# Full-height matmuls for the value term of the RWKV chunk recurrence, with the U half of the UV tile cleared first

A Trainium2 kernel in Tile, reviewed for correctness before it was run.

## The reference

~~~python
import math
import jax, jax.numpy as jnp
from jax import lax
import numpy as np
D_MODEL = 1024
BATCH = 1
SEQ = 128
DEPTH = 1
DEC_BATCH = 1
DEC_SEQ = 512
PAST_LEN = 128
F32 = jnp.float32
GRID_W = 64
DA_HEADS = 4
DA_HEAD_DIM = 64
DA_WIDTH = DA_HEADS * 2 * DA_HEAD_DIM
ROPE_PAIRS_PER_AXIS = DA_HEAD_DIM // 4
ROPE_BASE = 10000.0
Q_BLOCK = 128
RW_HEADS = 8
RW_HEAD_DIM = 64
RW_WIDTH = RW_HEADS * RW_HEAD_DIM
DECAY_LORA = 64
AAA_LORA = 64
GATE_LORA = 128
RW_COLS = 3 * RW_WIDTH + DECAY_LORA + AAA_LORA + GATE_LORA
RW_LNX_EPS = 64e-5
N_IN = 3 * DA_WIDTH + RW_COLS + 2 * D_MODEL
D_FF = 2816
CONV_W = 3
LN_EPS = 1e-5
ALPHA = (2.0 * DEPTH) ** 0.25
BETA = (8.0 * DEPTH) ** -0.25
kernel_name = 'hybrid_diffattn_birwkv7_prefix_dit_step'
def layer_norm(x, g, b, eps=LN_EPS):
    xf = x.astype(F32)
    mu = jnp.mean(xf, -1, keepdims=True)
    var = jnp.mean(jnp.square(xf - mu), -1, keepdims=True)
    return ((xf - mu) * lax.rsqrt(var + eps) * g + b).astype(x.dtype)
def rms_norm(x, g, eps=LN_EPS):
    xf = x.astype(F32)
    return (xf * lax.rsqrt(jnp.mean(jnp.square(xf), -1, keepdims=True) + eps) * g).astype(x.dtype)
def centred_taps(x):
    xp = jnp.pad(x, ((0, 0), (1, 1), (0, 0)))
    return xp[:, :-2], xp[:, 2:]
def axial_rope_tables(n):
    rows = n // GRID_W
    row = jnp.repeat(jnp.arange(rows, dtype=F32), GRID_W)
    col = jnp.tile(jnp.arange(GRID_W, dtype=F32), rows)
    inv = ROPE_BASE ** (-jnp.arange(ROPE_PAIRS_PER_AXIS, dtype=F32) / ROPE_PAIRS_PER_AXIS)
    ang = jnp.concatenate([row[:, None] * inv, col[:, None] * inv], -1)
    return jnp.cos(ang), jnp.sin(ang)
def apply_rope(x, cos, sin):
    half = x.shape[-1] // 2
    c = cos[None, :, None, None, :]
    s = sin[None, :, None, None, :]
    xf = x.astype(F32)
    x1, x2 = xf[..., :half], xf[..., half:]
    return jnp.concatenate([x1 * c - x2 * s, x2 * c + x1 * s], -1).astype(x.dtype)
def diff_attention(q, k, v, lam):
    B, Tq, H, _, d = q.shape
    nb = Tq // Q_BLOCK
    qb = jnp.moveaxis(q.reshape(B, nb, Q_BLOCK, H, 2, d), 1, 0)
    scale = d ** -0.5
    def block(qblk):
        s = jnp.einsum('bqhmd,bkhmd->bmhqk', qblk, k).astype(F32) * scale
        pr = jax.nn.softmax(s, axis=-1)
        a = pr[:, 0] - lam * pr[:, 1]
        return jnp.einsum('bhqk,bkhe->bqhe', a.astype(v.dtype), v)
    o = lax.map(block, qb)
    return jnp.moveaxis(o, 0, 1).reshape(B, Tq, H, 2 * d)
def rwkv7_scan(s0, r, w, k, v, a, b, reverse):
    xs = tuple(jnp.moveaxis(t.astype(F32), 1, 0) for t in (r, w, k, v, a, b))
    def step(S, inp):
        r_t, w_t, k_t, v_t, a_t, b_t = inp
        sa = jnp.einsum('bhvk,bhk->bhv', S, a_t)
        S = S * w_t[:, :, None, :] + sa[..., None] * b_t[:, :, None, :] + v_t[..., None] * k_t[:, :, None, :]
        return S, jnp.einsum('bhvk,bhk->bhv', S, r_t)
    s_final, ys = lax.scan(step, s0.astype(F32), xs, reverse=reverse)
    return jnp.moveaxis(ys, 0, 1), s_final
def trunk_layer(x, mod, p, layer, ctx=None):
    B, T, _ = x.shape
    sh1, sc1, g1, sh2, sc2, g2 = jnp.split(mod, 6, axis=-1)
    h = x * (1 + sc1) + sh1
    proj = h @ p['w_in']
    q, k, v, rw, gates = jnp.split(proj, [DA_WIDTH, 2 * DA_WIDTH, 3 * DA_WIDTH, 3 * DA_WIDTH + RW_COLS], axis=-1)
    q = q.reshape(B, T, DA_HEADS, 2, DA_HEAD_DIM)
    k = k.reshape(B, T, DA_HEADS, 2, DA_HEAD_DIM)
    v = v.reshape(B, T, DA_HEADS, 2 * DA_HEAD_DIM)
    lam_init = 0.8 - 0.6 * math.exp(-0.3 * layer)
    lq = p['da_lambda'].astype(F32)
    lam = jnp.exp(jnp.sum(lq[0] * lq[1])) - jnp.exp(jnp.sum(lq[2] * lq[3])) + lam_init
    if ctx is None:
        o_att = diff_attention(q, k, v, lam)
    else:
        k_ctx, v_ctx, s_ctx = ctx
        cos, sin = axial_rope_tables(T)
        keys = jnp.concatenate([apply_rope(k, cos, sin), k_ctx.astype(k.dtype)], axis=1)
        vals = jnp.concatenate([v, v_ctx.astype(v.dtype)], axis=1)
        o_att = diff_attention(apply_rope(q, cos, sin), keys, vals, lam)
    o_att = (rms_norm(o_att, p['da_subln_g']) * (1 - lam_init)).reshape(B, T, DA_WIDTH)
    prev, nxt = centred_taps(rw)
    mu = p['rw_mu']
    rw = rw + mu[0] * (prev - rw) + mu[1] * (nxt - rw)
    r, kr, vr, w_lo, a_lo, g_lo = jnp.split(
        rw, [RW_WIDTH, 2 * RW_WIDTH, 3 * RW_WIDTH, 3 * RW_WIDTH + DECAY_LORA, 3 * RW_WIDTH + DECAY_LORA + AAA_LORA], axis=-1)
    def heads(t):
        return t.reshape(B, T, RW_HEADS, RW_HEAD_DIM)
    r_h, v_h = heads(r), heads(vr)
    kk = heads((kr * p['rw_k_k']).astype(F32))
    kk = kk / jnp.maximum(jnp.sqrt(jnp.sum(kk * kk, -1, keepdims=True)), 1e-12)
    ys, bonus, states = [], [], []
    for d in range(2):
        w = -jax.nn.softplus(-(p['rw_w0'][d] + jnp.tanh(w_lo) @ p['rw_w_up'][d])) - 0.5
        decay = jnp.exp(-jnp.exp(w.astype(F32)))
        a = jax.nn.sigmoid(p['rw_a0'][d] + a_lo @ p['rw_a_up'][d])
        k_eff = heads(kr * (1 + (a - 1) * p['rw_k_a']))
        a_h = heads(a).astype(F32)
        if ctx is None:
            s0 = jnp.zeros((B, RW_HEADS, RW_HEAD_DIM, RW_HEAD_DIM), F32)
        else:
            s0 = s_ctx[:, d]
        y_d, s_d = rwkv7_scan(s0, r_h, heads(decay), k_eff, v_h, -kk, kk * a_h, reverse=(d == 1))
        ys.append(y_d)
        states.append(s_d)
        bonus.append(jnp.sum(r_h.astype(F32) * k_eff.astype(F32) * p['rw_r_k'], -1, keepdims=True))
    y_rw = layer_norm(ys[0] + ys[1], p['rw_lnx_g'].reshape(RW_HEADS, RW_HEAD_DIM),
                      p['rw_lnx_b'].reshape(RW_HEADS, RW_HEAD_DIM), eps=RW_LNX_EPS)
    y_rw = (y_rw + (bonus[0] + bonus[1]) * v_h.astype(F32)).reshape(B, T, RW_WIDTH).astype(x.dtype)
    g_rw = jax.nn.sigmoid(g_lo) @ p['rw_g_up']
    o_rw = (y_rw * g_rw) @ p['w_o_rwkv']
    ga, gb = jnp.split(jax.nn.sigmoid(gates), 2, axis=-1)
    mix = (ga * (o_att @ p['w_o_attn']) + gb * o_rw) @ p['w_out']
    x = layer_norm(ALPHA * x + g1 * mix, p['ln1_g'], p['ln1_b'])
    h = x * (1 + sc2) + sh2
    u, val = jnp.split(h @ p['w_up'], 2, axis=-1)
    prev, nxt = centred_taps(u)
    cw = p['conv_w']
    u = prev * cw[0] + u * cw[1] + nxt * cw[2] + p['conv_b']
    f = (jax.nn.gelu(u) * val) @ p['w_down']
    x = layer_norm(ALPHA * x + g2 * f, p['ln2_g'], p['ln2_b'])
    new_ctx = (k, v, jnp.stack(states, axis=1)) if ctx is None else None
    return x, new_ctx
def setup_inputs(seed: int = 0) -> dict:
    key = jax.random.key(seed)
    ks = iter(jax.random.split(key, 48))
    def nrm(shape, scale):
        return scale * jax.random.normal(next(ks), shape, F32)
    L = DEPTH
    D = D_MODEL
    return {
        'x_prompt': nrm((BATCH, SEQ, D), 1.0),
        'x_sample': nrm((DEC_BATCH, DEC_SEQ, D), 1.0),
        'cache_k': nrm((DEC_BATCH, L, PAST_LEN, DA_HEADS, 2, DA_HEAD_DIM), 1.0),
        'cache_v': nrm((DEC_BATCH, L, PAST_LEN, DA_HEADS, 2 * DA_HEAD_DIM), 1.0),
        'state_rwkv': nrm((DEC_BATCH, L, 2, RW_HEADS, RW_HEAD_DIM, RW_HEAD_DIM), 0.1),
        'c': nrm((DEC_BATCH, D), 1.0),
        'c_ctx': nrm((D,), 1.0),
        'w_ada': nrm((L, D, 6 * D), D ** -0.5),
        'b_ada': nrm((L, 6 * D), 0.02),
        'w_in': nrm((L, D, N_IN), D ** -0.5),
        'rw_mu': jax.random.uniform(next(ks), (L, 2, RW_COLS), F32, 0.0, 0.5),
        'rw_w0': nrm((L, 2, RW_WIDTH), 0.5),
        'rw_w_up': nrm((L, 2, DECAY_LORA, RW_WIDTH), 0.5 * DECAY_LORA ** -0.5),
        'rw_a0': nrm((L, 2, RW_WIDTH), 0.3),
        'rw_a_up': nrm((L, 2, AAA_LORA, RW_WIDTH), AAA_LORA ** -0.5),
        'rw_g_up': nrm((L, GATE_LORA, RW_WIDTH), GATE_LORA ** -0.5),
        'rw_k_k': 0.85 + nrm((L, RW_WIDTH), 0.05),
        'rw_k_a': 1.0 + nrm((L, RW_WIDTH), 0.05),
        'rw_r_k': nrm((L, RW_HEADS, RW_HEAD_DIM), 0.1),
        'rw_lnx_g': 1.0 + nrm((L, RW_WIDTH), 0.05),
        'rw_lnx_b': nrm((L, RW_WIDTH), 0.02),
        'da_lambda': nrm((L, 4, DA_HEAD_DIM), 0.1),
        'da_subln_g': 1.0 + nrm((L, 2 * DA_HEAD_DIM), 0.05),
        'w_o_attn': nrm((L, DA_WIDTH, D), DA_WIDTH ** -0.5),
        'w_o_rwkv': nrm((L, RW_WIDTH, D), RW_WIDTH ** -0.5),
        'w_out': nrm((L, D, D), BETA * D ** -0.5),
        'ln1_g': 1.0 + nrm((L, D), 0.05),
        'ln1_b': nrm((L, D), 0.02),
        'w_up': nrm((L, D, 2 * D_FF), D ** -0.5),
        'conv_w': nrm((L, CONV_W, D_FF), CONV_W ** -0.5),
        'conv_b': nrm((L, D_FF), 0.02),
        'w_down': nrm((L, D_FF, D), BETA * D_FF ** -0.5),
        'ln2_g': 1.0 + nrm((L, D), 0.05),
        'ln2_b': nrm((L, D), 0.02),
    }
def reference(x_prompt, x_sample, cache_k, cache_v, state_rwkv, c, c_ctx, w_ada, b_ada, w_in,
              rw_mu, rw_w0, rw_w_up, rw_a0, rw_a_up, rw_g_up, rw_k_k, rw_k_a, rw_r_k,
              rw_lnx_g, rw_lnx_b, da_lambda, da_subln_g, w_o_attn, w_o_rwkv, w_out,
              ln1_g, ln1_b, w_up, conv_w, conv_b, w_down, ln2_g, ln2_b):
    y_prompt = x_prompt
    y_sample = x_sample
    new_k, new_v, new_s = [], [], []
    for l in range(DEPTH):
        p = {
            'w_in': w_in[l], 'rw_mu': rw_mu[l], 'rw_w0': rw_w0[l], 'rw_w_up': rw_w_up[l],
            'rw_a0': rw_a0[l], 'rw_a_up': rw_a_up[l], 'rw_g_up': rw_g_up[l], 'rw_k_k': rw_k_k[l],
            'rw_k_a': rw_k_a[l], 'rw_r_k': rw_r_k[l], 'rw_lnx_g': rw_lnx_g[l], 'rw_lnx_b': rw_lnx_b[l],
            'da_lambda': da_lambda[l], 'da_subln_g': da_subln_g[l], 'w_o_attn': w_o_attn[l],
            'w_o_rwkv': w_o_rwkv[l], 'w_out': w_out[l], 'ln1_g': ln1_g[l], 'ln1_b': ln1_b[l],
            'w_up': w_up[l], 'conv_w': conv_w[l], 'conv_b': conv_b[l], 'w_down': w_down[l],
            'ln2_g': ln2_g[l], 'ln2_b': ln2_b[l],
        }
        mod_ctx = (jax.nn.silu(c_ctx) @ w_ada[l] + b_ada[l])[None, None, :]
        mod_lat = (jax.nn.silu(c) @ w_ada[l] + b_ada[l])[:, None, :]
        y_prompt, ctx_l = trunk_layer(y_prompt, mod_ctx, p, l)
        new_k.append(ctx_l[0])
        new_v.append(ctx_l[1])
        new_s.append(ctx_l[2])
        y_sample, _ = trunk_layer(y_sample, mod_lat, p, l,
                                  ctx=(cache_k[:, l], cache_v[:, l], state_rwkv[:, l]))
    return (y_prompt, y_sample, jnp.stack(new_k, axis=1), jnp.stack(new_v, axis=1), jnp.stack(new_s, axis=1))
_drawn_inputs = setup_inputs
def setup_inputs(seed=0):
    import zlib
    import numpy as np
    out = dict(_drawn_inputs(seed))
    spreads = {}
    factors = {'state_rwkv': 8.0,
     'rw_lnx_g': 8.0,
     'rw_lnx_b': 48.707,
     'da_lambda': 2.856,
     'da_subln_g': 8.0,
     'ln1_b': 2.996,
     'conv_b': 8.0,
     'ln2_b': 2.844}
    for name, (base, spread) in spreads.items():
        noise = np.random.default_rng([zlib.crc32(name.encode()), seed]).standard_normal(out[name].shape)
        drawn = base * np.exp(spread * noise) if base else spread * noise
        out[name] = __import__('jax').numpy.asarray(drawn.astype(out[name].dtype))
    for name, factor in factors.items():
        out[name] = (out[name] * factor).astype(out[name].dtype)
    return out
~~~

## The kernel before

This version failed with a data race:

~~~text
PsumBankConflict: PSUM bank conflict (core 0): PE WRITE(ps_ch_1802) and the earlier PE WRITE(ps_ch_1802) both use PSUM bank 5, partitions 0-31, and nothing orders them: the earlier instruction is PE instruction #990 and engine PE is only synchronized with PE instructions through #980. PSUM collision: two Tensor Engine matmuls from different row tiles (stationary operands at SBUF partitions 64 and 0, tiling mode 64x64) write the same PSUM bank quadrant (partitions 0-63 and 0-63) without ordering. The PE array runs different row tiles of one tiling mode concurrently; on trn2 this is NRT error 1004 (PSUM_COLLISION) at 4 or more fp32 columns per matmul and silently wrong sums at 1-2 columns. Order the two with a semaphore wait, or put them on different banks. (neuron-cc's scheduler fences such pairs, in a pass concourse does not run; Tile serializes the accesses to each PSUM bank.)
Prior Instruction I-1805 :  PE Matmult out=[dt.float32@ps_ch_1802_set+64:[[512, 64], [1, 64]]] in=[dt.float32@UV_1333_set+165056:[[2560, 64], [1, 64]], dt.float32@MS_1120_set+330112:[[5120, 64], [1, 64]]] start_tensor_calc=False stop_tensor_calc=False tile_size=(64, 64) tile_position=(64, 0) 
Current Instruction I-1807 :  PE Matmult out=[dt.float32@ps_ch_1802_set:[[512, 64], [1, 64]]] in=[dt.float32@ST_1789_set+128:[[1280, 64], [1, 64]], dt.float32@AR0_926_set+256:[[1280, 64], [1, 64]]] start_tensor_calc=False stop_tensor_calc=False tile_size=(64, 64) tile_position=(0, 0) 
~~~

Parts that the change does not touch are left out, as marked.

~~~python
import math
from contextlib import ExitStack
import numpy as np
import concourse.bass as bass
import concourse.tile as tile
from concourse import mybir
from concourse.masks import make_identity
from concourse._compat import with_exitstack
F32 = mybir.dt.float32
F32R = mybir.dt.float32r
AF = mybir.ActivationFunctionType
ALU = mybir.AluOpType
AX = mybir.AxisListType
PSUM = bass.MemoryType.PSUM
P = 128
TP, TS, T = 128, 512, 640
D = 1024
KB = D // P
DFF = 2816
NJ = DFF // P
ALPHA = 2.0 ** 0.25
LN_EPS = 1e-5
LNX_EPS = 64e-5
LAM_INIT = 0.8 - 0.6 * math.exp(-0.3 * 0)
HALF = T // 2
NCH = 10
CH = 64
FH = 1
QSB = 3
PINL = 0
LATE = (0, 0, 0, 0)
HJ, HR = 99, 6
TA = 0
FILLS = (1, 5, 0, 3, 5)
GROUPS = (5, 5, 5, 7)
XQ, XB, SB, GB = (), 2, 4, 7
ULO = ()
EX = (2, 5)
USM = (0, 1, 2, 3)
GLP = 0
FP = 0
UPB = 1
RXA = 1
TJS = 5
BD = ((1,1),(2,1),(3,1),(4,0),(4,1))
KV = ()
KS = ()
MQ = 0
PRE = 'gvggg'
RNB = ((0, 5),)
ADB = 8
AD = (0, 4, 8, 12, 16, 18, 18, 18, 18)
EVA = (1,2,3)
EVZ = (1, 3)
TP_ = (2,)
TPZ = (2,)
LOP = (0,3)
LOZ = (2,3)
EH = math.exp(-0.5)
@with_exitstack
def tile_layer(ctx, tc, x_prompt, x_sample, cache_k, cache_v, state_rwkv, c, c_ctx, w_ada, b_ada, w_in,
# ... lines 62 to 66 left out
    def chain(prev, bi):
        if prev is not None:
            tc.add_manual_dep(bi.ins, prev.ins.name,
# ... lines 70 to 72 left out
    const = ctx.enter_context(tc.tile_pool(name="const", bufs=1))
    wpool = ctx.enter_context(tc.tile_pool(name="wpool", bufs=2))
    psD = ctx.enter_context(tc.tile_pool(name="psD", bufs=2, space=PSUM))
    ident = const.tile([P, P], F32, name="ident")
    make_identity(nc, ident)
    mhalf = const.tile([P, 1], F32, name="mhalf")
    nc.gpsimd.memset(mhalf, -0.5)
    vecs0 = [("cc", c_ctx, 8), ("c", c, 8), ("bsh", b_ada[0:D], 8), ("bsc", b_ada[D:2 * D], 8)]
    vecs1 = [("mu0", rw_mu, 28), ("w0", rw_w0, 8), ("a0", rw_a0, 8), ("kk", rw_k_k, 4),
             ("ka", rw_k_a, 4), ("rk", rw_r_k, 4), ("lxg", rw_lnx_g, 4), ("lxb", rw_lnx_b, 4), ("sub", da_subln_g, 1),
# ... lines 83 to 90 left out
    vT = const.tile([P, 288], F32, name="vT")
    def load_vecs(lst, base, pool, queue, **kw):
        tl = pool.tile([P, P], F32, name=f"vrow{base}", **kw)
# ... lines 94 to 99 left out
    def turn_vecs(tl, r, base, pool, **kw):
        ps = pool.tile([P, 512], F32, name="ps_v", **kw)
# ... lines 102 to 105 left out
    s32 = const.tile([P, KB, 32], F32, name="s32")
    sil = const.tile([P, 2 * KB], F32, name="sil")
    modT = const.tile([P, 48, 2], F32, name="modT")
    mod_dram = tc.dram_tile([2, 6 * D], F32, name="mod_dram")
    def ada_steps(c0, n, load, ps, small):
# ... lines 111 to 113 left out
        def step(kb):
            wa = load(w_ada[kb * P:(kb + 1) * P, c0:c0 + n])
            if bank[0] is None:
                bank[0] = psD.tile([P, 512], F32, name="ps_d")
# ... lines 118 to 123 left out
        def finish():
# ... lines 125 to 131 left out
            ps2 = psD.tile([P, 512], F32, name="ps_d")
# ... lines 133 to 139 left out
    def ada_pool(pool, n, bufs):
        def load(src):
            wa = pool.tile([P, n], F32, name="wa", tag="wa", bufs=bufs)
            nc.sync.dma_start(out=wa, in_=src)
            return wa
        return load, lambda nm: pool.tile([P, 512], F32, name=nm, tag=nm, bufs=1)
    def mod(vec_i, kb, v):
        return modT[:, vec_i * 8 + kb, v:v + 1]
    SLAB = 4
    pin = tc.keep_in_program_order
    def load_w(src, kb, ncol=P, lo_eng=None, pin=lambda i: i):
        slabs = []
        for s0 in range(0, kb, SLAB):
            n = min(SLAB, kb - s0)
            ws = wpool.tile([P, n, ncol], F32, name="ws", tag="ws", bufs=3)
            pin(nc.sync.dma_start(out=ws, in_=src[s0 * P:(s0 + n) * P, :].rearrange("(k p) n -> p k n", p=P)))
            wh = wpool.tile([P, n, ncol], F32R, name="wh", tag="wh", bufs=3)
            wl = wpool.tile([P, n, ncol], F32R, name="wl", tag="wl", bufs=3)
# ... lines 158 to 169 left out
    def dense_steps(slabs, kb, xh, xl, evac, extra=0, new=None):
        pss = [None, None]
        for s0, n, wh, wl in slabs:
            for hf in range(2):
                sl = slice(hf * (HALF + extra), extra + (hf + 1) * HALF)
                if s0 == 0:
                    pss[hf] = new() if new else psD.tile([P, 512], F32, name="ps_d")
# ... lines 177 to 192 left out
    dv = const.tile([P, 14 + 8 + 8 + 4 + 4 + 4 + 1], F32, name="dv")
# ... lines 194 to 199 left out
    hpool = h_ctx.enter_context(tc.tile_pool(name="hpool", bufs=1, side="right"))
    hh = hpool.tile([P, KB, 2 + T], F32R, name="hh")
    hl = hpool.tile([P, KB, 2 + T], F32R, name="hl")
    def project_in(w, evac, scale=1.0, new=None):
        def ev(hf, pd):
            if hf == 0:
                ev.bs = const.tile([P, 2], F32, name="bs", tag="bs", bufs=2)
# ... lines 207 to 212 left out
    W_RW = 1536
    psR = mixin.enter_context(tc.tile_pool(name="psR", bufs=1, space=PSUM))
    def bank(pool, tag, bufs=1):
        return pool.tile([P, 512], F32, name="ps_" + tag, tag=tag, bufs=bufs)
    cb = mixin.enter_context(tc.tile_pool(name="cb", bufs=1))
    mk = cb.tile([P, 2, P], F32, name="mk")
    nc.sync.dma_start(out=mk, in_=masks.rearrange("d p n -> p d n"))
    bl = cb.tile([P, 2, P], F32, name="bl")
    nc.sync.dma_start(out=bl, in_=blocks.rearrange("d p n -> p d n"))
    bones, cmat = bl[:, 0, :], bl[:, 1, :]
    scm = cb.tile([P, NCH, 65], mybir.dt.bfloat16, name="scm")
    nc.gpsimd.memset(scm, 1.0)
    nc.gpsimd.memset(scm[:, :, 0:1], 0.0)
    raw = [cb.tile([P, 644], F32, name=f"raw{i}") for i in range(2)]
    for rt in raw:
        nc.gpsimd.memset(rt, 0.0)
    lw, xw, xa = (cb.tile([P, T], F32R, name=n_) for n_ in ("lw", "xw", "xa"))
    sg = cb.tile([P, T], F32, name="sg")
    with tc.tile_pool(name="start", bufs=1) as sp, tc.tile_pool(name="psS", bufs=2, space=PSUM) as psS:
        xts = [sp.tile([P, 5, 256], F32, name=f"xt{q}") for q in range(4)]
        wst = [sp.tile([P, SLAB, P], F32, name=f"wst{q}") for q in range(4)]
        shb = sp.tile([P, 512], F32, name="shb")
        sh = sp.tile([P, KB, 32], F32, name="sh")
        shh, shl = (sp.tile([P, KB, 32], F32R, name=n_) for n_ in ("shh", "shl"))
        v0 = load_vecs(vecs0, 256, sp, nc.scalar)
        wfh, wfl = (sp.tile([P, KB, 4, P], F32R, name=n_) for n_ in ("wfh", "wfl"))
        wab = [sp.tile([P, KB, 256], F32, name=f"wa{q}") for q in range(6)]
# ... lines 240 to 248 left out
        def ada1(ps, was, turned, dst, bias):
# ... lines 250 to 257 left out
            adas = sp.tile([P, n * P], F32, name="adas", tag=f"adas{n}", bufs=2 if n == 1 else 1)
# ... lines 259 to 275 left out
        nc.vector.memset(s32, 0.0)
        cv = vec("cc", 0, 16)
        nc.scalar.activation(out=sil, in_=cv, func=AF.Tanh, scale=0.5)
        nc.vector.tensor_scalar(out=sil, in0=sil, scalar1=0.5, scalar2=0.5, op0=ALU.mult, op1=ALU.add)
# ... lines 280 to 282 left out
        pss = [[psD.tile([P, 512], F32, name="ps_d") for _ in range(2)], [bank(psR, "m", 2) for _ in range(2)]]
        for q in range(4):
# ... lines 285 to 288 left out
            ps = psS.tile([P, 512], F32, name="ps_ada", tag="ada")
# ... lines 290 to 309 left out
        ps, ps2 = (psS.tile([P, 512], F32, name="ps_ada", tag="ada") for _ in range(2))
# ... lines 311 to 315 left out
        ps = psS.tile([P, 512], F32, name="ps_ada", tag="ada")
# ... lines 317 to 322 left out
        ps = psS.tile([P, 512], F32, name="ps_ada", tag="ada")
        for b in range(4):
            pq(nc.tensor.transpose(out=ps[:, b * 32:(b + 1) * 32], in_=shb[0:32, b * P:(b + 1) * P], identity=ident[0:32, 0:32]))
        bias0 = cb.tile([P, 4, 2], F32, name="bias0")
# ... lines 327 to 340 left out
        firsts = [[psD.tile([P, 512], F32, name="ps_d") for _ in range(2)], [bank(psR, "m", 2) for _ in range(2)]]
# ... lines 342 to 344 left out
    def token_shift(blk, out, pool, first=None, new=None):
# ... lines 346 to 356 left out
        tmp = pool.tile([P, 650], F32, name="shtmp", tag="f", bufs=FB)[:, 0:642]
# ... lines 358 to 362 left out
    psX = mixin.enter_context(tc.tile_pool(name="psX", bufs=2, space=PSUM))
    nx = [0]
    def newx():
        nx[0] += 1
        return (lambda: psD.tile([P, 512], F32, name="ps_d")) if nx[0] % 2 == 0 else lambda: psX.tile([P, 512], F32, name="ps_x", tag="x")
# ... lines 368 to 391 left out
    FB = 8
    rp = rwctx.enter_context(tc.tile_pool(name="rp", bufs=1, reuse_waits="tile"))
    def ft(name, w=T):
        return rp.tile([P, 650], F32, name=name, tag="f", bufs=FB)[:, 0:w]
# ... lines 396 to 408 left out
    R = [dict() for _ in range(4)]
    def rw_a(i):
        cs = slice(i * P, (i + 1) * P)
        upw = cb.tile([P, 2, P], F32, name="upw", tag="upw", bufs=1)
        nc.sync.dma_start(out=upw[0:64], in_=rw_w_up[:, :, cs].rearrange("d k n -> k d n"))
        nc.sync.dma_start(out=upw[64:128], in_=rw_a_up[:, :, cs].rearrange("d k n -> k d n"))
        ups_ = rp.tile([P, 2, 2, P], F32R, name="ups", tag="ups", bufs=UPB)
# ... lines 416 to 419 left out
        gup = cb.tile([P, P], F32, name="gup", tag="gup", bufs=2)
        nc.sync.dma_start(out=gup, in_=rw_g_up[:, cs])
        st_in = cb.tile([64, 2, 2, 64], F32, name="st_in", tag="st_in", bufs=2)
        for d in range(2):
            nc.sync.dma_start(out=st_in[:, d], in_=state_rwkv[d, 2 * i:2 * i + 2].rearrange("h v k -> v h k"))
        r, kr = (rp.tile([P, T], F32, name=n_, tag="rk", bufs=2) for n_ in ("r", "kr"))
        v = rp.tile([P, T], F32, name="v", tag="v", bufs=2)
# ... lines 427 to 432 left out
    def rsqrt_heads(x, op, floor):
# ... lines 434 to 436 left out
        rn = rp.tile([P, 5, 2], F32, name="rn", tag="rn", bufs=2)
# ... lines 438 to 451 left out
    PE_ = [nc.vector if ch == "v" else nc.gpsimd for ch in PRE]
    def rw_b(i):
# ... lines 454 to 465 left out
        AR = [rp.tile([P, NCH, 2, CH], F32, name=f"AR{d}", tag=f"ar{d}", bufs=2) for d in range(2)]
        BK = [rp.tile([P, NCH, 2, CH], F32, name=f"BK{d}", tag="bk", bufs=2) for d in range(2)]
        gs = rp.tile([P, 2, 12], F32, name="gs", tag="gs", bufs=2)
# ... lines 469 to 471 left out
        for d in range(2):
            ld = rp.tile([P, NCH, 65], F32, name="ld", tag="f", bufs=FB)
# ... lines 474 to 489 left out
            E = ld
# ... lines 491 to 494 left out
            tm = rp.tile([P, NCH], F32, name="tm", tag="tm", bufs=2)
# ... lines 496 to 504 left out
            md = rp.tile([P, NCH], F32, name="md", tag="md", bufs=2)
# ... lines 506 to 509 left out
            big = rp.tile([P, NCH, 65], F32, name="big", tag="f", bufs=FB)
# ... lines 511 to 518 left out
            PE_[1].tensor_tensor(out=AR[d][:, :, 0, rev], in0=kk3, in1=big[:, :, exc], op=ALU.mult)
            PE_[2].tensor_tensor(out=AR[d][:, :, 1, :], in0=r3, in1=big[:, :, inc], op=ALU.mult)
            yield 1
            nb = BK[d][:, :, 0, rev]
            nc.vector.scalar_tensor_tensor(out=nb, in0=ta.rearrange("p (c s) -> p c s", s=CH), scalar=1.0, in1=kk3, op0=ALU.add, op1=ALU.mult)
            yield 1
            nc.vector.scalar_tensor_tensor(out=nb, in0=nb, scalar=-0.5, in1=inv, op0=ALU.mult, op1=ALU.mult)
            yield 1
            nc.vector.tensor_scalar(out=ta, in0=ta, scalar1=hka[:, i:i + 1], scalar2=hka1[:, i:i + 1], op0=ALU.mult, op1=ALU.add)
            kf = ta
            PE_[3].tensor_tensor(out=kf, in0=kr, in1=ta, op=ALU.mult)
            yield 1
            kfs.append(kf)
            nc.vector.tensor_tensor(out=BK[d][:, :, 1, rev], in0=kf.rearrange("p (c s) -> p c s", s=CH), in1=inv, op=ALU.mult)
            yield 1
        nc.scalar.activation(out=gs, in_=gs, func=AF.Exp)
        bon = kfs[0]
        PE_[4].tensor_tensor(out=bon, in0=kfs[0], in1=kfs[1], op=ALU.add)
        nc.vector.scalar_tensor_tensor(out=bon, in0=bon, scalar=vec("rk", i), in1=r, op0=ALU.mult, op1=ALU.mult)
        vrev = ft("vrev")
        nc.scalar.copy(out=vrev.rearrange("p (c s) -> p c s", s=CH), in_=v.rearrange("p (c s) -> p c s", s=CH)[:, :, ::-1])
        R[i].update(AR=AR, BK=BK, gs=gs, bon=bon, vrev=vrev)
        yield 1
    def rw_c(i):
        AR, BK, v, vrev = (R[i][k] for k in ("AR", "BK", "v", "vrev"))
        MS = rp.tile([P, 4 * NCH, P], F32, name="MS", tag="ms")
        for j in range(5):
            pss = [bank(psR, "m", 2), bank(psR, "ch", 2)]
            prev = None
            for q in range(4):
                d, cc = (4 * j + q) // NCH, (4 * j + q) % NCH
                for e in range(2):
                    hs = slice(64 * e, 64 * e + 64)
                    prev = chain(prev, pq(nc.tensor.matmul(pss[e][:, q * P:(q + 1) * P], BK[d][hs, cc, :, :], AR[d][hs, cc, :, :], start=True, stop=True)))
            pull(4)
            d0, d1 = 4 * j // NCH, (4 * j + 3) // NCH
            for e, ps in enumerate(pss):
                q0 = e * 20 + 4 * j
                if d0 == d1:
                    nc.vector.tensor_tensor(out=MS[:, q0:q0 + 4, :], in0=ps.rearrange("p (c s) -> p c s", s=P),
                                            in1=mk[:, d0:d0 + 1, :].broadcast_to([P, 4, P]), op=ALU.mult)
                else:
                    nc.vector.tensor_tensor(out=MS[:, q0:q0 + 4, :].rearrange("p (d c) s -> p d c s", d=2),
                                            in0=ps.rearrange("p (d c s) -> p d c s", d=2, s=P),
                                            in1=mk.unsqueeze(2).broadcast_to([P, 2, 2, P]), op=ALU.mult)
        R[i].update(MS=MS)
    def rw_d(i):
        BK, v, vrev = (R[i][k] for k in ("BK", "v", "vrev"))
        UV = rp.tile([P, 2, 2, NCH, CH], F32, name="UV", tag="uv")
        R[i].update(UV=UV)
        for d, src in ((0, v), (1, vrev)):
            for p0, n in ((0, 4), (4, 1)):
                ps = bank(psR, "m", 2)
                for q in range(n):
                    pq(nc.tensor.transpose(out=ps[:, q * P:(q + 1) * P], in_=src[:, (p0 + q) * P:(p0 + q + 1) * P], identity=ident))
                for par in range(2):
                    nc.scalar.copy(
                        out=UV[64:128, :, d, 2 * p0 + par:2 * (p0 + n):2, :].rearrange("p e c s -> p c e s"),
                        in_=ps[64 * par:64 * par + 64, 0:n * P].rearrange("p (c e s) -> p c e s", e=2, s=CH))
                yield 1
        BT = rp.tile([P, 2 * NCH, P], F32, name="BT", tag="bt")
        R[i].update(BT=BT)
        for g in range(5):
            ps = bank(psR, "m", 2)
            for q in range(4):
                dc = g * 4 + q
                pq(nc.tensor.transpose(out=ps[:, q * P:(q + 1) * P], in_=BK[dc // NCH][:, dc % NCH, :, :], identity=ident))
            nc.scalar.copy(out=BT[:, g * 4:g * 4 + 4, :], in_=ps.rearrange("p (c s) -> p c s", s=P))
            yield 1
        R[i].update(d_in=1)
    def rw_i(i):
        MS = R[i]["MS"]
        X = rp.tile([104, 32, 32], F32, name="X", tag="st")
        tmp = rp.tile([104, 256], F32, name="tmpx", tag="tmpx")
        nc.gpsimd.memset(X[32:64], 0.0)
        prev = None
        for y in range(2):
            ps = bank(psR, "m", 2).rearrange("p (t s) -> p t s", s=32)
            for t in range(16):
                for b in range(2):
                    rows = slice(32 * b, 32 * b + 32)
                    prev = chain(prev, pq(nc.tensor.matmul(ps[64 * b:64 * b + 40, t, :], MS[rows, :, 32 * b + 16 * y + t], ident[rows, rows], start=True, stop=True)))
                if t % 8 == 7:
                    pull(6)
            for b in range(2):
                (nc.scalar.copy if b else nc.vector.tensor_copy)(out=X[64 * b:64 * b + 40, 16 * y:16 * y + 16, :], in_=ps[64 * b:64 * b + 40])
        Xf = X.rearrange("p t s -> p (t s)")
        nc.vector.memset(Xf[:, ::33], 1.0)
        for j in range(1, 31):
            n = 31 - j
            tv = tmp[:, 0:j * n].rearrange("p (t r) -> p t r", r=j)
            nc.vector.tensor_tensor(out=tv, in0=X[:, j:j + 1, 0:j].broadcast_to([104, n, j]),
                                    in1=X[:, j + 1:32, j:j + 1].broadcast_to([104, n, j]), op=ALU.mult)
            nc.vector.tensor_tensor(out=X[:, j + 1:32, 0:j], in0=X[:, j + 1:32, 0:j], in1=tv, op=ALU.add)
            side()
            pull(3)
        while "d_in" not in R[i]:
            side()
            pull(4)
        for y in (1, 0):
            ps = bank(psR, "m", 2)
            for u in (3, 2, 1, 0):
                c0 = 128 * (4 * y + u)
                prev = chain(prev, pq(nc.tensor.transpose(out=ps[:, 104 * u:104 * u + 104], in_=Xf[:, c0:c0 + 128], identity=ident[0:104, 0:104])))
            for q in range(4):
                for b in range(2):
                    t0 = 32 * b + 16 * y + q
                    (nc.scalar.copy if b else nc.vector.tensor_copy)(
                        out=MS[32 * b:32 * b + 32, :, t0:t0 + 13:4],
                        in_=ps[32 * q:32 * q + 32, 0:416].rearrange("p (u r) -> p r u", u=4)[:, 64 * b:64 * b + 40, :])
        pull(24)
    def rw_m(i):
        AR, BT, UV, gs, st_in, MS = (R[i][k] for k in ("AR", "BT", "UV", "gs", "st_in", "MS"))
        Y11 = rp.tile([32, 40, 32], F32, name="Y11", tag="bk", bufs=2)
        nc.vector.transpose(out=Y11, in_=MS[0:32, :, 0:32])
        pull(10)
        Vt = rp.tile([64, 40, 32], F32, name="Vt", tag="bk", bufs=2)
        ps = bank(psR, "m", 2)
        for ix in range(40):
            g, sl = ix % 4, ix // 4
            pq(nc.tensor.matmul(ps[32 * g:32 * g + 32, sl * 32:sl * 32 + 32], MS[0:32, ix, 32:64], Y11[:, ix, :], start=True, stop=True))
        for g in range(4):
            (nc.scalar.copy if g % 2 else nc.vector.tensor_copy)(
                out=Vt[32:64, g::4, :], in_=ps[32 * g:32 * g + 32, 0:320].rearrange("p (c s) -> p c s", s=32))
        pull(10)
        ps = bank(psR, "m", 2)
        for ix in range(40):
            g, sl = ix % 4, ix // 4
            pq(nc.tensor.matmul(ps[32 * g:32 * g + 32, sl * 32:sl * 32 + 32], Vt[32:64, ix, :], MS[32:64, ix, 32:64], start=True, stop=True))
        for g in range(4):
            (nc.scalar.copy if g % 2 else nc.vector.tensor_copy)(
                out=MS[0:32, g::4, 32:64], in_=ps[32 * g:32 * g + 32, 0:320].rearrange("p (c s) -> p c s", s=32))
        ST = rp.tile([P, 2, NCH, CH], F32, name="ST", tag="st")
        ps = bank(psR, "m", 2)
        for d in range(2):
            pq(nc.tensor.transpose(out=ps[:, d * 64:d * 64 + 64], in_=st_in[:, d, :, :], identity=ident[0:64, 0:64]))
            nc.vector.tensor_scalar(out=ST[:, d, 2 if d == 0 else 9, :], in0=ps[:, d * 64:d * 64 + 64],
                                    scalar1=gs[:, d, 10:11], scalar2=None, op0=ALU.mult)
        pull(6)
        FS = rp.tile([P, 2, CH], F32, name="FS", tag="fs")
        UVf = UV.rearrange("p e d c s -> p e (d c) s")
        def gap(n):
            side()
            pull(n)
        def begin(ins, state):
            ps = bank(psR, "ch", 2)
            for k, (d, cc) in enumerate(ins):
                for e in range(2):
                    ix = e * 20 + d * NCH + cc
                    pq(nc.tensor.matmul(ps[64 * e:64 * e + 64, k * 64:k * 64 + 64], MS[64:128, ix, 0:64], UV[64:128, e, d, cc, :],
                                        start=k == 0, stop=k == 1 and not state))
            return ps
        def step(ps, ins, rs, state, last, then):
            r1, pu, pst = (ps[:, 128 * q:128 * q + 128] for q in range(3))
            if state:
                for k, (d, cc) in enumerate(ins):
                    for e in range(2):
                        pq(nc.tensor.matmul(r1[64 * e:64 * e + 64, k * 64:k * 64 + 64], AR[d][64 * e:64 * e + 64, cc, 0, :],
                                            ST[64 * e:64 * e + 64, d, cc, :], start=False, stop=k == 1))
            R1 = rp.tile([64, 2, 2, CH], F32, name="R1", tag="r1", bufs=2)
            for e in range(2):
                (nc.scalar.copy if e else nc.vector.tensor_copy)(out=R1[:, e], in_=r1[64 * e:64 * e + 64, :].rearrange("p (k s) -> p k s", s=CH))
            gap(8)
            for k, (d, cc) in enumerate(ins):
                for e in range(2):
                    ix = e * 20 + d * NCH + cc
                    pq(nc.tensor.matmul(pu[64 * e:64 * e + 64, k * 64:k * 64 + 64], MS[0:64, ix, 0:64], R1[:, e, k, :], start=True, stop=True))
            for e in range(2):
                (nc.scalar.copy if e else nc.vector.tensor_copy)(
                    out=UVf[0:64, e, rs, :], in_=pu[64 * e:64 * e + 64, :].rearrange("p (k s) -> p k s", s=CH))
            if last is None:
                return None
            gap(6)
            for k, (d, cc) in enumerate(ins):
                for e in range(2):
                    pq(nc.tensor.matmul(pst[64 * e:64 * e + 64, k * 64:k * 64 + 64], BT[:, d * NCH + cc, 64 * e:64 * e + 64],
                                        UV[:, e, d, cc, :], start=True, stop=True))
            for k, (d, cc) in enumerate(ins):
                dst = FS[:, d, :] if last else ST[:, d, cc + 1 - 2 * d, :]
                src = pst[:, k * 64:k * 64 + 64]
                g = gs[:, d, cc:cc + 1]
                if not state:
                    nc.vector.tensor_scalar(out=dst, in0=src, scalar1=g, scalar2=None, op0=ALU.mult)
                else:
                    S0g = rp.tile([P, CH], F32, name="S0g", tag="s0g", bufs=3)
                    nc.scalar.activation(out=S0g, in_=ST[:, d, cc, :], func=AF.Copy, scale=g)
                    nc.vector.scalar_tensor_tensor(out=dst, in0=src, scalar=g, in1=S0g, op0=ALU.mult, op1=ALU.add)
            nxt = begin(*then) if then else None
            gap(8)
            return nxt
        need(i, "v_in")
        steps = []
        for s in range(8):
            steps.append(([(0, 2 + s), (1, 9 - s)], slice(2 + s, 20 - s, 17 - 2 * s), True, None if s == 7 else False))
            if s < 2:
                steps.append(([(0, s), (1, 1 - s)], slice(s, 12 - s, 11 - 2 * s), s == 1, s == 1))
        ps = begin(steps[0][0], steps[0][2])
        for n, st in enumerate(steps):
            ps = step(ps, *st, (steps[n + 1][0], steps[n + 1][2]) if n + 1 < len(steps) else None)
        ps = bank(psR, "m", 2)
        fo = rp.tile([64, 2, P], F32, name="fo", tag="tmpx")
# ... lines 720 to 722 left out
        for d in range(2):
            nc.sync.dma_start(out=new_s[d, 2 * i:2 * i + 2].rearrange("e v k -> v e k"), in_=fo[:, d, :].rearrange("p (e k) -> p e k", e=2))
        R[i].update(UV=UV, ST=ST)
    def rw_e(i):
        AR, MS, UV, ST = (R[i][k] for k in ("AR", "MS", "UV", "ST"))
        y = ft("y")
        for c0, n in ((0, 2), (2, 8)):
            ps = bank(psR, "m", 2)
            vals = [(d, cc, 0) for cc in range(c0, c0 + n) for d in range(2)]
            states = [(d, cc, 1) for cc in range(c0, c0 + n) for d in range(2) if (d, cc) not in ((0, 0), (1, 1))]
            todo = vals + states
            prev = None
            for z, (d, cc, kind) in enumerate(todo):
                for e in range(2):
                    hs = slice(64 * e, 64 * e + 64)
                    w, x = (ST[hs, d, cc, :], AR[d][hs, cc, 1, :]) if kind else (UV[:, e, d, cc, :], MS[:, e * 20 + d * NCH + cc, 64:128])
                    prev = chain(prev, pq(nc.tensor.matmul(ps[hs, (cc - c0) * 64:(cc - c0) * 64 + 64], w, x, start=z == 0, stop=z == len(todo) - 1)))
            nc.scalar.copy(out=y[:, c0 * 64:(c0 + n) * 64], in_=ps[:, 0:n * 64])
        R[i].update(y=y)
# ... lines 742 to 775 left out
    OB = 4
    AQ = nc.scalar
    PQ = nc.sync
    fl = fctx.enter_context(tc.tile_pool(name="fill", bufs=1, side="right", reuse_waits="tile"))
    rope = fl.tile([P, 2, 72], F32, name="rope")
# ... lines 781 to 785 left out
    def values(n4):
        vt = fl.tile([P, T], F32, name="vt", tag="o", bufs=OB)
# ... lines 788 to 790 left out
        def turned():
            vs = fl.tile([P, 5, P], F32, name="vs", tag="o", bufs=OB)
# ... lines 793 to 801 left out
    def qk(h, col, out, scale, new):
# ... lines 803 to 806 left out
        sw = fl.tile([P, TS], F32, name="sw", tag="o", bufs=OB)
# ... lines 808 to 812 left out
    def qk_head(h):
        def ot(name, dt=F32):
            return fl.tile([P, T], dt, name=name, tag="o", bufs=OB)
# ... lines 816 to 838 left out
    def stored(t_, dst):
        hi = fl.tile([P, T], F32R, name="qkh", tag="o", bufs=OB)
# ... lines 841 to 845 left out
    def gate(br, n):
        tg = fl.tile([P, T], F32, name="tg", tag="o", bufs=OB)
# ... lines 848 to 889 left out
    mosp = wctx.enter_context(tc.tile_pool(name="mosp", bufs=1, reuse_waits="tile"))
    actx = ExitStack()
    ap_ = actx.enter_context(tc.tile_pool(name="att", bufs=1, reuse_waits="tile"))
    psA = actx.enter_context(tc.tile_pool(name="psA", bufs=1, space=PSUM, reuse_waits="tile"))
    def abank(tag):
        return psA.tile([P, 512], F32, name=tag, tag=tag)
    lq = ap_.tile([1, 4, 64], F32, name="lq")
    nc.scalar.dma_start(out=lq, in_=da_lambda.rearrange("(o a) k -> o a k", o=1))
    lp = ap_.tile([1, 2, 64], F32, name="lp")
    nc.vector.tensor_tensor(out=lp, in0=lq[:, 0::2, :], in1=lq[:, 1::2, :], op=ALU.mult)
    ls = ap_.tile([1, 2], F32, name="ls")
    nc.vector.tensor_reduce(out=ls, in_=lp, axis=AX.X, op=ALU.add)
    nc.scalar.activation(out=ls, in_=ls, func=AF.Exp)
    l1 = ap_.tile([1, 1], F32, name="l1")
    nc.vector.tensor_tensor(out=l1, in0=ls[:, 1:2], in1=ls[:, 0:1], op=ALU.subtract)
    nc.vector.tensor_scalar(out=l1, in0=l1, scalar1=-LAM_INIT, scalar2=None, op0=ALU.add)
    ones1 = ap_.tile([1, P], F32, name="ones1")
# ... lines 907 to 909 left out
    nlam = ap_.tile([P, 1], F32, name="nlam")
    nc.vector.tensor_copy(out=nlam, in_=ps[:, 0:1])
    def load_head(h):
        qs, kh, kl = [], [], []
        for m in range(2):
            rows = slice(64 * m, 64 * m + 64)
            for lst, nm, w, z, ys, nb in ((qs, "qs", T, 0, (0, 1), QSB), (kh, "ks", T + P, 1, (0, 0), 2 * QSB), (kl, "ks", T + P, 1, (1, 1), 2 * QSB)):
                t_ = ap_.tile([P, w], F32R, name=nm, tag=nm, bufs=nb)
# ... lines 918 to 920 left out
        V = ap_.tile([P, 6, P], F32, name="V", tag="V", bufs=2)
        nc.sync.dma_start(out=V[:, 0:5, :], in_=v_dram[h].rearrange("b p n -> p b n"))
        nc.sync.dma_start(out=V[:, 5, :], in_=cache_v[:, h * P:(h + 1) * P])
        oh = ap_.tile([P, 5, P], F32, name="oh", tag="oh", bufs=2)
        ss = ap_.tile([P, 5], F32, name="ss", tag="ss", bufs=2)
        return V, qs, kh, kl, oh, ss
    def attend(head, t5):
# ... lines 928 to 931 left out
        zz = ap_.tile([P, 2], F32, name="zz", tag="zz", bufs=2)
        for m in range(2):
            S = psA.tile([P, 2, 512], F32, name="S", tag="S", bufs=2)
# ... lines 935 to 938 left out
            mx = ap_.tile([P, 1], F32, name="mx", tag="mx", bufs=2)
            nc.vector.tensor_reduce(out=mx, in_=S[:, :, 0:nh], axis=AX.XY, op=ALU.max, negate=True)
            pt = ap_.tile([P, 2 * nh], F32, name="pt", tag="pt", bufs=4).rearrange("p (z n) -> p z n", z=2)
            nc.scalar.activation(out=pt[:, :, 0:nh], in_=S[:, :, 0:nh], func=AF.Exp, bias=mx, accum_out=zz[:, m:m + 1])
            pz.append(pt)
        rz = ap_.tile([P, 2], F32, name="rz", tag="rz", bufs=2)
# ... lines 945 to 948 left out
        aT = ap_.tile([P, 5 * P], F32, name="aT", tag="aT", bufs=2)
# ... lines 950 to 961 left out
        junk = ap_.tile([P, P], F32, name="junk", tag="junk", bufs=1)
        nc.scalar.activation(out=junk, in_=oh[:, t5, :], func=AF.Square, accum_out=ss[:, t5:t5 + 1])
    def finish_head(h, head):
# ... lines 965 to 968 left out
        Tp = psA.tile([P, 2, 512], F32, name="S", tag="S", bufs=2)
# ... lines 970 to 975 left out
    wap = actx.enter_context(tc.tile_pool(name="wap", bufs=1, reuse_waits="tile"))
    mos = [mosp.tile([P, 4, T], F32R, name=f"mo{x}") for x in "hl"]
# ... lines 978 to 989 left out
    def load_split(pool, nm, src):
        th, tl = (pool.tile([P, 4, T], F32R, name=nm + x, bufs=1) for x in "hl")
        for q in range(4):
            tf = pool.tile([P, T], F32, name="tf", tag="tf", bufs=2)
# ... lines 994 to 996 left out
    def project(pool, br, xs, wo, n):
        tg = pool.tile([P, T], F32, name="tg", tag="tg", bufs=3)
# ... lines 999 to 1014 left out
    opool = op_ctx.enter_context(tc.tile_pool(name="opool", bufs=1, side="right", reuse_waits="tile"))
    oph, opl = (opool.tile([P, 7, 4, HALF], F32R, name=f"op{x}") for x in "hl")
    mpool_ctx = ExitStack()
    mpool = mpool_ctx.enter_context(tc.tile_pool(name="mpool", bufs=1, side="right", reuse_waits="tile"))
    mh = mpool.tile([P, KB, T], F32R, name="mh")
    ml = mpool.tile([P, KB, T], F32R, name="ml")
    with tc.tile_pool(name="yp", bufs=2, reuse_waits="tile") as yp:
        for n in range(KB):
            ma = yp.tile([P, T], F32, name="ma", tag="ma", bufs=3)
# ... lines 1024 to 1029 left out
    tail = ctx.enter_context(tc.tile_pool(name="tail", bufs=1, reuse_waits="tile"))
    zacc = tail.tile([P, 5, D], F32, name="zacc")
    sc2 = tail.tile([P, 2, KB, 2], F32, name="sc2")
# ... lines 1033 to 1036 left out
    def norm_stats(z, pool):
        st = pool.tile([P, 2, 6], F32, name="bst", tag="bst", bufs=2)
# ... lines 1039 to 1041 left out
    def norm_rest(st, pool):
        mv = pool.tile([P, 2], F32, name="bmv", tag="bmv", bufs=2)
# ... lines 1044 to 1047 left out
    psF = ctx.enter_context(tc.tile_pool(name="psF", bufs=1, space=PSUM, reuse_waits="tile"))
    def five_banks():
        return [psF.tile([P, 512], F32, name=f"acc{t}", tag=f"acc{t}") for t in range(5)]
# ... lines 1051 to 1054 left out
    wup = ctx.enter_context(tc.tile_pool(name="wup", bufs=1, reuse_waits="tile"))
    ups = []
    def load_up(j, pool):
        if j:
            for c0 in (j * P, DFF + j * P):
                ws = pool.tile([P, KB, P], F32, name="wu", tag="wu", bufs=4)
# ... lines 1061 to 1063 left out
        for q in range(4):
            k0, c0 = 4 * (q % 2), DFF * (q // 2)
            ws = wpool.tile([P, 4, P], F32, name="ws", tag="ws", bufs=3) if q < 3 else wup.tile([P, 4, P], F32, name="w0")
            pin(nc.sync.dma_start(out=ws, in_=w_up[k0 * P:(k0 + 4) * P, c0:c0 + P].rearrange("(k p) n -> p k n", p=P)))
            ups.append(ws)
    with tc.tile_pool(name="p_out", bufs=1, reuse_waits="tile") as po:
        def gate_half(pool, y):
            gb1 = pool.tile([P, 2, 512], F32, name=f"gb1{y}")
            pin(nc.sync.dma_start(out=gb1, in_=mod_dram[:, 2 * D + 512 * y:2 * D + 512 * y + 512].partition_broadcast(P)))
            return gb1
        def residual(ps, t5, zs, gb1):
            tmp = po.tile([P, 512], F32, name="gm", tag="gm", bufs=2)
# ... lines 1076 to 1080 left out
        pa = ada_ctx.enter_context(tc.tile_pool(name="p_ada", bufs=1, reuse_waits="tile"))
        def load_ada(src):
            wa = pa.tile([P, 512], F32, name="wa", tag="wa", bufs=ADB)
# ... lines 1084 to 1086 left out
        for y in range(2):
            adas += ada_steps(5 * D + 512 * y, 512, load_ada, psF.tile([P, 512], F32, name="ps_ada", tag="extra"),
                              lambda nm: pa.tile([P, P], F32, name=nm, tag=nm, bufs=1))
# ... lines 1090 to 1104 left out
        po2 = ada_ctx.enter_context(tc.tile_pool(name="p_out2", bufs=1, reuse_waits="tile"))
        zs = slice(512, 1024)
        wo = []
        for k in range(KB):
            ws = wpool.tile([P, 512], F32, name="ws", tag="ws", bufs=3)
            pin(nc.sync.dma_start(out=ws, in_=w_out[k * P:(k + 1) * P, zs]))
            hi, lo = ((po if k < 4 else po2).tile([P, 512], F32R, name=f"{n_}{k}") for n_ in ("woh", "wol"))
# ... lines 1112 to 1114 left out
        for t5 in range(5):
# ... lines 1116 to 1122 left out
            hf = po2.tile([P, KB, P], F32, name="hf2", tag="hf2", bufs=2)
            tt = po2.tile([P, 3, 4, 64], F32, name="tt", tag="tt", bufs=2)
            for k0 in (0, 4):
                pt = psD.tile([P, 512], F32, name="ps_d")
# ... lines 1127 to 1146 left out
    with tc.tile_pool(name="mlp", bufs=2, reuse_waits="tile") as mp:
        gb2 = mp.tile([P, 2, D], F32, name="gb2", bufs=1)
        nc.scalar.dma_start(out=gb2, in_=mod_dram[:, 5 * D:6 * D].partition_broadcast(P))
        ln_ctx = ExitStack()
        lnp = ln_ctx.enter_context(tc.tile_pool(name="lnp", bufs=1, reuse_waits="tile"))
        more, lnb = [], [None]
        def carry(i):
            if i % 5 == 0:
                lnb[0] = lnp.tile([P, D], F32, name="lnb", tag="lnb")
# ... lines 1156 to 1159 left out
        def row(name):
            return mp.tile([P, 644], F32, name=name, tag="row", bufs=4)
        ur = [mp.tile([P, 644], F32, name=f"ur{i}", bufs=1) for i in range(2)]
        for t_ in ur:
            nc.gpsimd.memset(t_, 0.0)
        def up_weights(j):
# ... lines 1166 to 1168 left out
            s1, s2, s3, s4 = (mp.tile([P, 4, P], F32, name="sums", tag="sums", bufs=SB) for _ in range(4))
# ... lines 1170 to 1173 left out
            for q, a in enumerate((a11, s2, a12, s1, s4, s3, a22)):
                wh, wl = ((more[0] if more and q in XQ else wpool).tile([P, 4, P], F32R, name=n_, tag=n_, bufs=XB if more and q in XQ else 3) for n_ in ("wh", "wl"))
# ... lines 1176 to 1178 left out
        def ffn_block(j):
# ... lines 1180 to 1182 left out
            s1, u2, u3, s5 = (mp.tile([P, HALF], F32, name=n_, tag="s", bufs=4) for n_ in ("s1", "u2", "u3", "s5"))
# ... lines 1184 to 1188 left out
            def product(q, b):
                wh, wl = ops[q]
                ps = (psF.tile([P, 512], F32, name="ps_e", tag="extra") if q in EX else psD.tile([P, 512], F32, name="ps_d"))[:, 0:HALF]
# ... lines 1192 to 1217 left out
            gh = mp.tile([P, T], F32R, name="gh", tag="gh", bufs=GB)
            gl = mp.tile([P, T], F32R, name="gl", tag="gl", bufs=GB)
# ... lines 1220 to 1226 left out
        def down(j, first, last, g, col, accs):
            ws = wpool.tile([P, 512], F32, name="ws", tag="ws", bufs=3)
            nc.sync.dma_start(out=ws, in_=w_down[j * P:(j + 1) * P, col:col + 512])
            wh, wl = (wpool.tile([P, 512], F32R, name=n_, tag=n_, bufs=3) for n_ in ("wh", "wl"))
# ... lines 1231 to 1237 left out
        def finish(t5, acc, st):
# ... lines 1239 to 1242 left out
            nm = mp.tile([P, 1], F32, name="nm", tag="nm", bufs=2)
# ... lines 1244 to 1254 left out
        TJ = TJS
        starts = [sum(groups[:i]) for i in range(len(groups))]
        gs = {}
        def block(j):
# ... lines 1259 to 1261 left out
            if j == 9:
                ln_ctx.close()
                more.append(ln_ctx.enter_context(tc.tile_pool(name="xp", bufs=1, reuse_waits="tile")))
        block(0)
        for j0, n in zip(starts, groups):
# ... lines 1267 to 1290 left out
            ep = op_ctx.enter_context(tc.tile_pool(name="ep", bufs=1, side="right", reuse_waits="tile"))
            lnb2 = ep.tile([P, 2, D], F32, name="lnb2", bufs=1)
# ... lines 1293 to 1295 left out
            for t5 in range(5):
                st = ep.tile([P, 2, 6], F32, name=f"st{t5}", bufs=1)
# ... lines 1298 to 1302 left out
            for j, g in list(zip(js, gs_))[n - TJ:]:
                ws = wpool.tile([P, 512], F32, name="ws", tag="ws", bufs=3)
                nc.sync.dma_start(out=ws, in_=w_down[j * P:(j + 1) * P, 512:1024])
                wh, wl = (ep.tile([P, 512], F32R, name=f"{n_}{j}", bufs=1) for n_ in ("wdh", "wdl"))
# ... lines 1307 to 1313 left out
def _constants():
    n = TS
    row = np.repeat(np.arange(n // 64, dtype=np.float32), 64)
    col = np.tile(np.arange(64, dtype=np.float32), n // 64)
# ... lines 1318 to 1320 left out
    cos, sin = np.tile(cos, (4, 1)), np.concatenate([-sin, sin, -sin, sin], 0)
# ... lines 1322 to 1327 left out
    masks = np.stack([np.tile(np.concatenate([strict, incl], 1), (2, 1)), np.tile(np.concatenate([strict, incl_r], 1), (2, 1))])
# ... lines 1329 to 1331 left out
_SHAPES = {
# ... lines 1333 to 1339 left out
_OUTS = [((TP, D), (1, TP, D)), ((TS, D), (1, TS, D)), ((TP, 512), (1, 1, TP, 4, 2, 64)), ((TP, 512), (1, 1, TP, 4, 128)),
         ((2, 8, 64, 64), (1, 1, 2, 8, 64, 64))]
def kernel(**inputs):
# ... lines 1343 to 1348 left out
    for name, a in given.items():
        arrays[f"in_{name}_dram"] = a
        args.append(nc.dram_tensor(f"in_{name}_dram", a.shape, mybir.dt.from_np(a.dtype), kind="ExternalInput").ap())
    for i, (shape, _) in enumerate(_OUTS):
        args.append(nc.dram_tensor(f"out_{i}_dram", shape, F32, kind="ExternalOutput").ap())
# ... lines 1354 to 1358 left out
~~~

## The change

The value term of each chunk's right-hand side should be computed by a matmul over all 128 partitions instead of partitions 64 to 127. It then no longer shares the 64x64 tiling mode with the state matmuls that accumulate into the same PSUM bank. The upper half of `UV` is cleared in `rw_d`, so the extra 64 rows contribute exact zeros until the chunk's own U is stored there. The rest of the recurrence keeps its order, its two rotating `ch` banks and its accumulation flags.

~~~diff
--- before.py
+++ after.py
@@ -565,8 +565,9 @@
     def rw_d(i):
         BK, v, vrev = (R[i][k] for k in ("BK", "v", "vrev"))
         UV = rp.tile([P, 2, 2, NCH, CH], F32, name="UV", tag="uv")
         R[i].update(UV=UV)
+        nc.gpsimd.memset(UV[0:64], 0.0)
         for d, src in ((0, v), (1, vrev)):
             for p0, n in ((0, 4), (4, 1)):
                 ps = bank(psR, "m", 2)
                 for q in range(n):
@@ -664,9 +665,9 @@
             ps = bank(psR, "ch", 2)
             for k, (d, cc) in enumerate(ins):
                 for e in range(2):
                     ix = e * 20 + d * NCH + cc
-                    pq(nc.tensor.matmul(ps[64 * e:64 * e + 64, k * 64:k * 64 + 64], MS[64:128, ix, 0:64], UV[64:128, e, d, cc, :],
+                    pq(nc.tensor.matmul(ps[64 * e:64 * e + 64, k * 64:k * 64 + 64], MS[:, ix, 0:64], UV[:, e, d, cc, :],
                                         start=k == 0, stop=k == 1 and not state))
             return ps
         def step(ps, ins, rs, state, last, then):
             r1, pu, pst = (ps[:, 128 * q:128 * q + 128] for q in range(3))
~~~

## The check

The check is the build for the chip, then a run in the instruction-level simulator with its race detector on. The run must end, and the outputs must be finite and agree with the reference within bounds. The ways it can end:

A. it passes
B. a data race: two accesses to the same memory (SBUF, PSUM or DRAM) that nothing orders, a PSUM bank conflict among them
C. a semaphore race: a wait that different increments can meet, or an increment or clear that is not ordered with a wait and can change what the wait sees
D. deadlock or hang: instructions wait on each other for ever, whether the build finds the cycle, the simulator stops, or the run times out
E. NaN or inf turns up in an output or on the way
F. wrong values: finite, but they differ from the reference by more than the check allows
G. a read of memory that was never written or still holds another tile's data, or an access out of bounds
H. the build refuses the kernel: no space, an operand or instruction that the hardware rules do not allow, or a check of the builder such as low-precision accumulation
I. the chip stops the program with an error

## The review, before the run

**PSUM bank `ch`, PE against PE.** This is what failed before. `begin` now uses `MS[:, ix, 0:64]`, which is K=128, M=64, tile 128x64 at (0, 64e).

The state matmuls that follow without a wait are 64x64 at (64e, 64e). The rule concerns different row tiles of one tiling mode, and the modes now differ. `rw_e` already mixes the two the same way: K=128 `vals`, then 64-row `states`, in one bank.

The old error stopped at the first step, chunks (0,2) and (1,9), so the later pairs need checking:
- State e=0 and e=1 use different row tiles but write partitions 0-63 and 64-127, so they share no quadrant.
- State e=1 (row tile 64) and `pu` e=1 (row tile 0) share mode and quadrants. `R1[:, 1]` is copied by ScalarE after the last state matmul, and `pu` e=1 reads that copy, so a PE → ACT → PE chain orders them. For e=0 the row tile is the same.
- `pst` is 128x64 and waits for the `UVf[0:64, e, rs, :]` copies, which read `pu`.
- The next `begin` takes the other `ch` slot. A slot returns two steps later, after its readers have released it.

**Written bits.** `start=k == 0` clears the bank once for each e, over disjoint quadrant pairs. The k=1 matmul finds clear bits and overwrites. The state matmuls then add on columns 0-127. `pu` and `pst` start afresh after r1 has been copied out. The wider K changes neither the output quadrants nor the flags.

**Zeros in `UV[0:64]`.** The steps visit (0,2..9), (1,9..2), (0,0), (1,1), (0,1), (1,0), each once. U for a chunk is stored only in its own step, after its `begin`. The look-ahead `begin(*then)` touches a different chunk. The slices agree: s=0 gives 2 and 19, s=7 gives 9 and 12, and the two prompt steps give 0, 11 and 1, 10. The added term is therefore zero times M.

**Finite M.** Zero times NaN would spoil this. `rw_c` writes all 128 rows and columns of `MS`. `rw_i` replaces the diagonal blocks, and `rw_m` writes `MS[0:32, g::4, 32:64]` before the first `begin`. The lower-left block is masked to zero. `pu` reads the same 64x64 block anyway.

**Memset ordering and slot.** The GpSimd memset writes partitions 0-63 and the ScalarE copies write 64-127, so they are disjoint. PE reads both, and Tile tracks those reads and the later U writes. `uv` has one slot, so the memset waits for `rw_e` of the previous head pair. It is traced in the same generator advance as the first copy, so the order of tiles within the tag is unchanged. `X` follows a similar pattern: a GpSimd memset, then other engines in a reused slot.

**Build rules.** Memset of `[64, 2, 2, 10, 64]` is contiguous fp32 in SBUF with four free dims, which fits a 4-D pattern. A stationary operand of [128, 64] with output at partition 64 already occurs in `pst`. No tile is added.

**Values after the old stopping point.** R1 = K-part · V + A · S0, with stationary `[s, t]` or `[k, t]` and moving `[s, v]` or `[k, v]`, is consistent. The inverse is stored as `[r, t]`, and used as the stationary operand it gives the needed transpose. The off-diagonal block M11·N12·M22 comes out as `[r, t]`. The copy of `st_in` into chunks (0,2) and (1,9) and the state update g·(pst + ST) together write every `ST` chunk that `rw_e` reads; (0,0) and (1,1) are excluded there.

**Least trust.** The unwaited change from 128x64 to 64x64 in one bank, and the steps and head pairs that the earlier run never reached. The driver that orders `rw_d` and `rw_e` is not shown, but its tracing order does not change.

Chances: A 0.82, B 0.07, C 0.01, D 0.02, E 0.01, F 0.03, G 0.01, H 0.02, I 0.01.

Forecast: A

## The result

The version passed the check. It also gave the right result on a Trainium2 chip.

## Why

**The conflict that stopped the version before.** Its report can be placed. The earlier write reads `UV` at +165056 = 64·2560 + 19·64, which is e=0, d=1, cc=9. The later write reads `ST` at +128, which is d=0, cc=2. Both belong to the first entry of `steps`, whose chunks are (0,2) and (1,9). A `begin` matmul with its stationary operand at partition 64 was followed, with no wait, by a state matmul at partition 0. Both ran in 64x64 mode and wrote partitions 0-63 of one bank.

**Why the pair is now accepted.** `MS[:, ix, 0:64], UV[:, e, d, cc, :]` contracts over 128 partitions, so the value matmul has a single row tile in a 128x64 mode. The tool message and the Trainium skill's "PSUM — Partial Sum Buffer" state the collision for different row tiles of one tiling mode. This pair no longer has that form. The diff puts no wait between the two groups, so the changed operand shape is the likely reason that the report went away.

**The other 64-row matmuls in the bank.** State matmuls use row tile 64e and write partitions 64e to 64e+63, so e=0 and e=1 never share a quadrant. The `pu` matmuls all use row tile 0, and for e=1 that meets the state matmul of row tile 64 in the same quadrants. There `out=R1[:, e], in_=r1[64 * e:64 * e + 64, :]` reads the state result and `pu` reads `R1[:, e, k, :]`, so a copy stands between them. Had nothing ordered `pu` after that state matmul, the same form of conflict would have stood one stage later (not run).

**The zeros.** The added rows contribute `MS[0:64, ix, 0:64]` times `UV[0:64, e, d, cc, :]`. `nc.gpsimd.memset(UV[0:64], 0.0)` makes the second factor zero until the chunk's own `out=UVf[0:64, e, rs, :]` copy. The ten steps cover the 20 (d, cc) pairs once each, and `begin(*then)` looks ahead only to chunks whose U is not yet stored. So every `begin` meets zeros.

Without the memset, `begin` would read 64 rows that its own `UV` tile had not written: NaN in the simulator where nothing had been stored before, or an earlier tile's bytes, a read that the simulator refuses (not run). A `begin` issued for a chunk after its U was stored would add a finite wrong term (not run). Memsetting the whole tile after the copies from `ps` would erase V (not run). The line stands before those copies and covers only partitions 0-63.

**The first factor.** It must be finite, since zero times NaN is NaN. `rw_c` writes all rows and columns of `MS`, and `rw_i` and `rw_m` rewrite blocks of it before the first `begin`.

**Accumulation.** `start=k == 0` clears the written bits of the bank once per e. The k=1 matmul overwrites where the bits are clear, and the state matmuls with `start=False` add. On a chip, setting start on k=1 as well would clear the k=0 bits, and the k=0 state product would then replace the value term (not run). The wider contraction changes neither the output partitions nor these flags.

**What is not settled.** Both edits came together, so no run separates them. The old run stopped in the first step it reached, so this pass is the first evidence shown for the later steps and for `rw_e`. Whether the PE array can overlap a 128x64 matmul with a following 64x64 one inside one bank is neither stated in the tool message nor measured on the PSUM page; the evidence for it is the clean runs.

## On a chip

A simulator pass leaves open whether an unwaited change from 128x64 to 64x64 tiling in one PSUM bank and quadrant is safe in the array's real timing: between two TensorE writes, the PSUM skill page reports measured collisions only for row tiles of one mode. The reported chip run gave the right result, which is evidence for this kernel; nothing shown gives a general rule.

## The review in hindsight

The forecast was right. The deciding step was "The rule concerns different row tiles of one tiling mode, and the modes now differ", followed by the search for other 64-row pairs in the bank, which found the `pu` case for e=1 and closed it with the `R1` copy. The second needed step was counting the steps to show that each `begin` comes before its chunk's U, so the added rows are zero.

One support was weaker than it sounded: "`rw_e` already mixes the two the same way". `rw_e` takes `ST` from `R[i]`, which `rw_m` fills at its end, and the earlier run stopped inside a recurrence step. No run shown had accepted that mix in `rw_e`, so it was at most a second instance of the same open question and not a precedent; its matmuls also go through `chain`, whose body is only partly printed. The review did name the mode change and the unreached steps as least trusted, which was the right place.

"The lower-left block is masked to zero" rests on mask values that the printed code does not fully show. The argument did not need it, because finite values suffice.

## What to carry to other kernels

When matmuls with fewer than 128 contraction rows accumulate into one PSUM bank, list the row tile, tiling mode and output quadrants of each, and look for two row tiles of one mode in one quadrant with no wait between them. The tool message names two cures: a semaphore wait, or different banks. Widening one group to the full height can also remove such a pair, but no stated rule says that the mode change needs no wait, so it has to be tried on a chip. With it, every added row must be written, one factor must be zero there, and the other must be finite. Check that the zeros still stand at each read, including look-ahead reads. After a fix, search the rest of the bank's life for the same pattern, since the earlier failure hid all that came after it.
